# A change to a kernel

A Trainium2 kernel in raw Bass. Each change is traced through the code before it is run; then its result is given, and at the end why.

## The inputs

From the reference program:

~~~python
D_MODEL = 1024
BATCH = 1
SEQ = 512
DEPTH = 2
DEC_BATCH = 8
DEC_SEQ = 4
PAST_LEN = 4096
PAGE_SIZE = 128
POOL_WIDTH = 256
POOL_WINDOWS = (2, 4, 8, 16)
POOL_GROUPS = 4
POOL_GROUP_DIM = POOL_WIDTH // POOL_GROUPS
POOL_HIST = max(POOL_WINDOWS) - 1
CONV_WIDTH = 256
CONV_K = 31
CONV_HIST = CONV_K - 1
N_HEADS = 8
QK_NOPE = 64
QK_ROPE = 32
V_HEAD = 64
Q_LORA = 192
KV_LORA = 128
ROPE_BASE = 10000.0
Q_BLOCK = 128
SCONV_WIDTH = 256
SCONV_K = 3
SCONV_HIST = SCONV_K - 1
N_BRANCH = 4
IN_COLS = POOL_WIDTH + 2 * CONV_WIDTH + Q_LORA + KV_LORA + QK_ROPE + 3 * SCONV_WIDTH + N_BRANCH * D_MODEL
N_GROUPS = 4
EXPERTS_PER_GROUP = 4
N_EXPERTS = N_GROUPS * EXPERTS_PER_GROUP
TOP_K = 2
D_FF_EXPERT = 256
ALPHA = (2 * DEPTH) ** 0.25
BETA = (8 * DEPTH) ** -0.25
LN_EPS = 1e-5
RMS_EPS = 1e-6
kernel_name = 'hybrid_pool_conv_mla_shortconv_hmoe_step'
~~~

The reference program's inputs, by name, type and shape:

~~~text
x_prompt: float32 [1, 512, 1024]
x_sample: float32 [8, 4, 1024]
cache_ckv: float32 [2, 320, 128, 128]
cache_krope: float32 [2, 320, 128, 32]
state_pool: float32 [2, 8, 15, 256]
state_conv: float32 [2, 8, 30, 256]
state_sconv: float32 [2, 8, 2, 256]
page_table: int32 [8, 32]
ln1_g: float32 [2, 1024]
ln1_b: float32 [2, 1024]
ln2_g: float32 [2, 1024]
ln2_b: float32 [2, 1024]
w_in: float32 [2, 1024, 5984]
pool_w: float32 [2, 4, 64, 64]
pool_scale: float32 [2, 256]
conv_w: float32 [2, 31, 256]
conv_b: float32 [2, 256]
conv_ln_g: float32 [2, 256]
conv_ln_b: float32 [2, 256]
q_norm_g: float32 [2, 192]
kv_norm_g: float32 [2, 128]
w_uq: float32 [2, 192, 768]
w_uk: float32 [2, 128, 8, 64]
w_uv: float32 [2, 128, 8, 64]
sconv_w: float32 [2, 3, 256]
p_pool: float32 [2, 256, 1024]
p_conv: float32 [2, 256, 1024]
p_attn: float32 [2, 512, 1024]
p_sconv: float32 [2, 256, 1024]
w_o: float32 [2, 1024, 1024]
router_g: float32 [2, 1024, 4]
router_g_b: float32 [2, 4]
router_e: float32 [2, 1024, 16]
router_e_b: float32 [2, 16]
exp_w_gate: float32 [2, 16, 1024, 256]
exp_w_up: float32 [2, 16, 1024, 256]
exp_w_down: float32 [2, 16, 256, 1024]
~~~

## The kernel

This version passes the check below. Parts that the changes do not touch are left out, as marked.

~~~python
from contextlib import ExitStack
import concourse.bass as bass
from concourse import mybir
ALU = mybir.AluOpType
ACT = mybir.ActivationFunctionType
AX = mybir.AxisListType
F32 = mybir.dt.float32
I32 = mybir.dt.int32
P = 128
D = 1024
KD = D // P
SEQ = 512
DB = 8
# ... lines 14 to 18 left out
DEPTH = 2
PAGE = 128
NPAGE = 32
POOLW, POOLH = 256, 15
CONVW, CONVK, CONVH = 256, 31, 30
NH, NOPE, ROPE, VH = 8, 64, 32, 64
# ... lines 25 to 31 left out
NEG = -1e30
# ... lines 33 to 37 left out
SLOTS = 7
TAPS = CONVK + SCK
SLOT = 2048
LOADS = NPAGE // 8
PAIRS = LOADS // 2
# ... lines 43 to 50 left out
def due(k, sem, n):
    return sem, k.base.get(sem.num, 0) + n
class Chain:
    def __init__(self, k, engine, sem):
        self.k, self.engine, self.sem, self.n = k, engine, sem, 0
    def step(self, ins):
        ins.then_inc(self.sem, 1)
        self.n += 1
    def settle(self, behind=0):
        if self.n > behind:
            self.engine.wait_ge(*due(self.k, self.sem, self.n - behind))
def slot_ready(k, pe, pos):
    fills = sum(p % SLOTS == pos % SLOTS and p not in POS_SKIP for p in range(pos + 1)) + (pos % SLOTS == POS_QK)
    pe.wait_ge(*due(k, k.w_in[pos % SLOTS], 16 * fills))
def slot(k, pos, tiles, width):
    return k.ring[:, pos % SLOTS, 0:tiles * width].rearrange("p (k n) -> p k n", k=tiles)
def fill(k, sp, pos, tiles, width, src):
    before = [p for p in range(pos) if p not in POS_SKIP]
    last = [n for n, p in enumerate(before) if p % SLOTS == pos % SLOTS]
    if last:
        sp.wait_ge(*due(k, k.w_free, last[-1] + 1))
    sp.dma_start(slot(k, pos, tiles, width), src).then_inc(k.w_in[pos % SLOTS], 16)
POS_PROJ = 0
POS_QK = 6
POS_SKIP = (8, 9, 10)
# ... lines 76 to 94 left out
def load_start(k):
    nc = k.nc
    @nc_block(nc)
    def _(block):
# ... lines 99 to 107 left out
        def _(act):
# ... lines 109 to 115 left out
            act.dma_start(k.pages[:], pt.broadcast_to([P, DB * NPAGE])).then_inc(k.s_const, 16)
# ... lines 117 to 179 left out
A_WIDTH = [256] * 6 + [QL, KVL]
A_COLUMN = [C_POOL, C_A, C_B, C_SC, C_SC + SCW, C_SC + 2 * SCW, C_QA, C_KV]
A_ROWS = {("qa", 1): QL - P + ROPE}
# ... lines 183 to 214 stand in the diff
    if pos == POS_QK:
        both = slot(k, pos, KD, w + ROPE)
        sp.dma_start(both[:, :, 0:w], src[:, :, c:c + w]).then_inc(k.w_in[pos], 16)
        sp.dma_start(both[:, :, w:w + ROPE], src[:, :, C_KV + KVL:C_KV + KVL + ROPE]).then_inc(k.w_in[pos], 16)
# ... lines 219 to 223 left out
def first_rows(k, queue, l):
    d, one = k.d, bass.ds(l, 1)
    for name, at, n in ROWS:
        queue.dma_start(k.prow[at:at + n, :], d[name][one].rearrange("a (c p) -> (a c) p", p=P)).then_inc(k.s_prm, 16)
    for at, lo, n, out in ((40, 0, P, 0), (41, P, QL - P, 0), (41, 0, 2 * P - QL, QL - P)):
# ... lines 229 to 231 left out
def first_inputs(k, sp, l):
    d, one = k.d, bass.ds(l, 1)
# ... lines 234 to 240 left out
def project(k, l, n2):
    nc, d, ps = k.nc, k.d, k.ps
    @nc_block(nc)
    def _(block):
        @block.sync
        def _(sp):
            one = bass.ds(l, 1)
# ... lines 248 to 250 left out
            for pos in range(EARLY, SLOTS):
# ... lines 252 to 263 left out
            sp.dma_start(k.rbias[:, 0:NG], d["router_g_b"][one].broadcast_to([P, NG])).then_inc(k.s_prm2, 16)
            sp.dma_start(k.rbias[:, NG:NG + NE], d["router_e_b"][one].broadcast_to([P, NE])).then_inc(k.s_prm2, 16)
# ... lines 266 to 275 left out
        def _(act):
# ... lines 277 to 284 left out
            for u, (name, c, pos) in enumerate(A_UNITS):
# ... lines 286 to 295 left out
                elif name == "qa":
# ... lines 297 to 301 left out
                    last = nc.scalar.activation(k.qa[0:r, c], src[0:r], ACT.Identity, scale=k.prm[0:r, 40 + c:41 + c])
                    if c == 1:
                        last = nc.scalar.copy(k.qa[r:m, c], src[r:m])
# ... lines 305 to 385 left out
            t.then_inc(k.a_mm, 1)
        @block.vector
        def _(dve):
# ... lines 389 to 396 stand in the diff
            dve.wait_ge(*due(k, k.a_evac, 3))
            dve.wait_ge(*due(k, k.a_zero, 3))
            for c in range(2):
                for src, sums, view, t in ((k.up_p[:, c], k.wp, prompt, POOLH + SEQ), (k.up_s[:, c], k.ws, sample, POOLH + DS)):
                    last, step, i = src, 1, 0
                    for _ in range((2, 4)[c]):
                        lo = 64 if (c, i) in ((0, 1), (1, 3)) else 0
                        out = sums[i % 2]
                        ch.settle()
                        o, a, b = (x[lo:P, ..., s:e] for x, s, e in ((out, 2 * step - 1, t), (last, 2 * step - 1, t), (last, step - 1, t - step)))
                        ch.step(v.tensor_tensor(o, a, b, ALU.add))
                        keep = {(0, 0): 0, (0, 1): 64, (1, 2): 0, (1, 3): 64}.get((c, i))
                        if keep is not None:
                            ch.settle()
# ... lines 411 to 419 left out
                            ch.settle()
                            ch.step(v.tensor_tensor(dst, dst, u, ALU.subtract))
                        last, step, i = out, 2 * step, i + 1
# ... lines 423 to 427 left out
            ch.settle()
# ... lines 429 to 431 left out
            for tap in range(CONVK):
                for c in range(2):
                    for src, dst in zip(windows(k.glu_p, k.glu_s, c, tap), (prompt(k.y[:, c]), sample(k.y[:, c]))):
                        if tap == 0:
                            ch.step(v.tensor_scalar(dst, src, k.cw[:, c, 0:1], k.prm[:, 34 + c:35 + c], ALU.mult, ALU.add))
                        else:
                            ch.settle(3)
# ... lines 439 to 444 left out
            ch.settle()
            v.tensor_copy(k.stat[:, 0:1], k.prm[:, 32:33]).then_inc(k.a_done, 1)
            for tap in range(SCK):
                for c in range(2):
                    for src, dst in zip(windows(k.v_p, k.v_s, c, tap), (prompt(k.cv[:, c]), sample(k.cv[:, c]))):
                        if tap == 0:
                            ch.step(v.tensor_scalar(dst, src, k.sw[:, c, 0:1], None, ALU.mult))
                        else:
                            ch.settle(3)
                            ch.step(v.scalar_tensor_tensor(dst, src, k.sw[:, c, tap:tap + 1], dst, ALU.mult, ALU.add))
# ... lines 455 to 474 stand in the diff
B_AT = {name.split(":")[0]: n for n, name in enumerate(B_UNITS)}
HEADK = NOPE + ROPE
def b_taken(engine, upto):
    return sum(name.endswith(engine) for name in B_UNITS[:upto])
def attend(k, l):
    nc, d, ps = k.nc, k.d, k.ps
    TURNS = 4 * 4
    S, T, O = 0, 4, 6
    V, MISC = 6, 7
    BLOCKS = KVL // 32
    KEYS = 8 * 32
    fresh = ps[:, S, KEYS:2 * KEYS]
    def quadrant(b):
        return slice(32 * b, 32 * b + 32)
    def bank(name):
        return ps[:, 2 * (B_AT[name] % 4):2 * (B_AT[name] % 4) + 2, :]
    def both(name, m=P):
# ... lines 492 to 495 left out
    def _(block):
        @block.sync
        def _(sp):
            one = bass.ds(l, 1)
            sp.dma_start(d["new_pool_prompt"][one, 0].rearrange("a t c -> (a t) c"), k.tail[0:POOLH, 0, :]).then_inc(k.s_out, 16)
            sp.dma_start(d["new_conv_prompt"][one, 0].rearrange("a t c -> (a t) c"), k.tail[0:CONVH, 1, :]).then_inc(k.s_out, 16)
            sp.dma_start(d["new_sconv_prompt"][one, 0].rearrange("a t c -> (a t) c"), k.tail[0:SCH, 2, :]).then_inc(k.s_out, 16)
            for b in range(DB):
                h, r = b // 4, DS * (b % 4)
                for s, (out, a, z) in enumerate(((d["new_pool_sample"], POOLH - DS, POOLH), (d["new_conv_sample"], CONVH - DS, CONVH))):
                    sp.dma_start(out[one, b, a:z].rearrange("a t c -> (a t) c"), k.stail[r:r + DS, s, h, :]).then_inc(k.s_out, 16)
                sp.dma_start(d["new_sconv_sample"][one, b].rearrange("a t c -> (a t) c"), k.stail[r + DS - SCH:r + DS, 2, h, :]).then_inc(k.s_out, 16)
            sp.wait_ge(*due(k, k.b_A, b_taken("A", B_AT["ckvn"] + 1)))
            sp.wait_ge(*due(k, k.b_D, b_taken("D", B_AT["krn"] + 1)))
            for dst, full, part, w in ((d["new_ckv_prompt"], k.ckvn, None, KVL), (d["new_krope_prompt"], k.krn, None, ROPE)):
                for i in range(4):
                    sp.dma_start(dst[one, 0, i * P:(i + 1) * P].rearrange("a t c -> (a t) c"), full[:, i, :]).then_inc(k.s_out, 16)
# ... lines 513 to 530 stand in the diff
                nc.gpsimd.tensor_copy(k.k96[NOPE:HEADK, 4 * g:4 * g + 4].rearrange("p n (h t) -> p n h t", h=2), keys).then_inc(k.b_kk, 1)
# ... lines 532 to 553 stand in the diff
            s = nc.scalar
            def take(name):
                act.wait_ge(*due(k, k.b_mm, B_AT[name] + 1))
            def taken(ins):
                ins.then_inc(k.b_A, 1)
            def queries(i):
                take(f"qn{i}")
                for e in range(2):
                    t = s.copy(k.q96[0:NOPE, 2 * i + e], both(f"qn{i}")[NOPE * e:NOPE * e + NOPE])
# ... lines 563 to 567 left out
            taken(s.activation(k.rk[:], both("kss"), ACT.Sqrt, scale=1.0 / KVL, bias=k.eps[:, 1:2]))
# ... lines 569 to 578 left out
            taken(s.activation(k.rc[:], both("cvar"), ACT.Sqrt, scale=1.0 / CONVW, bias=k.eps[:, 0:1]))
# ... lines 580 to 584 left out
            for c in range(2):
                take(f"mix{c}")
                taken(s.activation(k.aa[:, c], both(f"mix{c}"), ACT.Identity, scale=k.prm[:, 32 + c:33 + c]))
# ... lines 588 to 599 left out
            for i in range(TURNS + 2):
                j = i - 2
                if j >= 0:
                    if j >= 1:
                        act.wait_ge(*due(k, k.c_v, j))
                    for e in range(2):
                        act.wait_ge(*due(k, k.c_t, 2 * j + e + 1))
                        s.copy(k.probT[:, e, 0:width(j)], ps[:, T + e, 0:width(j)]).then_inc(k.c_pt, 1)
                if i < TURNS:
                    act.wait_ge(*due(k, k.c_m, i + 1))
                    if i >= 3:
                        act.wait_ge(*due(k, k.c_t, 2 * (i - 2)))
# ... lines 612 to 617 left out
            act.wait_ge(*due(k, k.c_t, 2 * TURNS))
            for u in range(STEPS):
# ... lines 620 to 626 left out
                for g in range(2):
                    act.wait_ge(*due(k, k.d_pt, 2 * u + g + 1))
                    if u == 0:
                        act.wait_ge(*due(k, k.c_v, TURNS))
                    else:
                        act.wait_ge(*due(k, k.d_pv, 2 * u + g - 1))
                    s.copy(k.pT[:, g].rearrange("p j n -> p (j n)"), ps[:, T + g, :]).then_inc(k.d_ptc, 1)
        @block.vector
        def _(dve):
# ... lines 636 to 664 left out
            ch.settle()
# ... lines 666 to 668 left out
            ch.settle()
            for c in range(2):
                ch.step(v.tensor_tensor(k.yc[:, c], k.yc[:, c], k.rc[:], ALU.mult))
            ch.settle()
            v.tensor_copy(k.stat[:, 1:2], k.eps[:, 0:1]).then_inc(k.b_z, 1)
            for t in range(2):
                take(f"qr{t}")
                taken(v.tensor_copy(k.qr[:, t], both(f"qr{t}")))
            for t in range(2):
                take(f"rot{t}")
                taken(v.tensor_tensor((k.t1, k.t2)[t][:], both(f"rot{t}"), flat(k.sin), ALU.mult))
# ... lines 680 to 682 left out
            taken(v.tensor_tensor(k.qs.rearrange("p b (n t) -> p b n t", t=DS), bank("ql")[:, 0, 0:NH * 32].rearrange("p (n b t) -> p b n t", n=NH, t=DS),
                                  k.rq[:, 4:36].rearrange("p (b t) -> p b t", t=DS)[:, :, None, :].broadcast_to([P, DB, NH, DS]), ALU.mult))
            ch.settle()
# ... lines 686 to 696 left out
            ch.settle()
# ... lines 698 to 703 left out
            i = v.tensor_tensor(k.qrep[:, 4].rearrange("p b (n t) -> p b n t", n=NH), bank("qdr")[:, 0, 0:256].rearrange("p (n b t) -> p b n t", n=NH, t=DS),
                                k.rq[:, 4:36].rearrange("p (b t) -> p b t", t=DS)[:, :, None, :].broadcast_to([P, DB, NH, DS]), ALU.mult)
            taken(i)
            def divide(i):
                dve.wait_ge(*due(k, k.c_exp, 2 * i + 2))
                ch.step(v.reciprocal(k.rs[:, i, :], k.sm[:, i, :]))
                ch.settle()
                for e in range(2):
                    p = k.prob[:, i % 3, e, 0:width(i)]
                    v.tensor_scalar(p, p, k.rs[:, i, e:e + 1], None, ALU.mult).then_inc(k.c_on, 1)
            def block_keep(qb):
                dve.wait_ge(*due(k, k.c_v, 4 * qb + 4))
# ... lines 716 to 731 stand in the diff
                dve.wait_ge(*due(k, k.d_pv, 2 * u + 2))
                dve.wait_ge(*due(k, k.d_o, u + 1))
                v.scalar_tensor_tensor(k.outs[:, h, :], k.outs[:, h, :], k.fade[:, h, i:i + 1], ps[:, V, 0:P], ALU.mult, ALU.add).then_inc(k.d_o, 1)
                if i == LOADS - 1:
                    ch2.settle()
                    ch2.step(v.reciprocal(k.sums[:, h, 0:1], k.sums[:, h, 0:1]))
                    ch2.settle()
# ... lines 739 to 744 left out
            for i in range(TURNS):
# ... lines 746 to 748 left out
                ch.step(v.tensor_tensor(s[:, :, w - P:w], s[:, :, w - P:w], k.cmask[:, None, :].broadcast_to([P, 2, P]), ALU.add))
                ch.settle()
                ch.step(v.tensor_reduce(k.mx[:, i, :], s[:, :, 0:w], AX.X, ALU.max))
                ch.settle()
                v.tensor_scalar(k.nm[:, i, :], k.mx[:, i, :], k.nrq[:, i // 4:i // 4 + 1], None, ALU.mult).then_inc(k.c_m, 1)
                if i >= 1:
# ... lines 755 to 762 stand in the diff
            dve.wait_ge(*due(k, k.d_sn, 1))
            ch2.step(v.tensor_copy(k.maskT[:], fresh[:, 32:32 + HS]))
            ch2.settle()
            for h in range(2):
                ch2.step(v.tensor_tensor(k.sn[:, h, :], fresh[:, h * HS:(h + 1) * HS], k.maskT[:], ALU.add))
            ch2.settle()
            for h in range(2):
                ch2.step(v.reduce_max(k.mxs[:, h, 0:1], k.sn[:, h, :], AX.X))
            ch2.settle()
# ... lines 772 to 776 left out
            dve.wait_ge(*due(k, k.c_t, 2 * TURNS))
            for b in range(4):
                turn_rotary(1, b)
# ... lines 780 to 783 left out
            for u in range(STEPS):
                h, i = u // LOADS, u % LOADS
                dve.wait_ge(*due(k, k.d_s, u + 1))
                ch2.step(v.tensor_reduce(k.top[:, u:u + 1], ps[:, 0:4, 0:KEYS], AX.XY, ALU.max))
                ch2.settle()
                ch2.step(v.tensor_tensor(k.mxs[:, h, i + 1:i + 2], k.mxs[:, h, i:i + 1], k.top[:, u:u + 1], ALU.max))
                ch2.settle()
                v.tensor_scalar(k.nmx[:, h, i + 1:i + 2], k.mxs[:, h, i + 1:i + 2], -SCALE, None, ALU.mult).then_inc(k.d_m, 1)
                if u == 0:
                    dve.wait_ge(*due(k, k.d_pvn, 1))
                    v.tensor_copy(k.outs[:].rearrange("p h n -> p (h n)"), ps[:, V, 0:2 * P]).then_inc(k.d_o, 1)
                if u + 1 < STEPS:
# ... lines 796 to 800 left out
                ch2.settle()
                ch2.step(v.scalar_tensor_tensor(k.sums[:, h, 0:1], k.sums[:, h, 0:1], k.fade[:, h, i:i + 1], k.sums[:, h, i + 1:i + 2], ALU.mult, ALU.add))
                if u + 2 < STEPS:
                    for b in range(4):
                        turn_rotary(u + 2, b)
                    turn_keys(4 * u + 8)
                    turn_keys(4 * u + 9)
                if u == LOADS + 1:
                    finish(0)
            gather_values(STEPS - 1)
            finish(1)
        @block.tensor
        def _(pe):
# ... lines 814 to 900 left out
            def scores(i):
                qb, pair = i // 4, i % 4
# ... lines 903 to 908 left out
            def values(j):
                qb, pair = j // 4, j % 4
# ... lines 911 to 913 left out
                for b in range(qb + 1):
                    for e in range(2):
                        n = 2 * pair + e
                        t = m.matmul(ps[VH * e:VH * e + VH, O + qb % 2, pair * P:(pair + 1) * P], k.vh[:, b, n * VH:(n + 1) * VH],
                                     k.probT[:, e, b * P:(b + 1) * P], start=(b == 0), stop=(b == qb), skip_group_check=True)
                t.then_inc(k.c_v, 1)
            def turn(j):
                for e in range(2):
# ... lines 922 to 926 left out
                    t.then_inc(k.c_t, 1)
            def new_scores():
                pe.wait_ge(*due(k, k.c_exp, 2 * TURNS - 2))
                m.transpose(fresh[:, 32:32 + HS], k.nmask[0:HS, 0:4].rearrange("p b q -> p (b q)"), k.ident[0:HS, 0:HS])
                for h in range(2):
                    for b in range(4):
                        out = fresh[quadrant(b), h * HS:(h + 1) * HS]
# ... lines 934 to 936 left out
            def cache_scores(s):
                h = s // LOADS
                pe.wait_ge(*due(k, k.d_kr, 4 * s + 4))
                pe.wait_ge(*due(k, k.d_kc, 4 * s + 4))
                if s >= 1:
                    pe.wait_ge(*due(k, k.d_exp, s))
                else:
                    pe.wait_ge(*due(k, k.d_m, 2))
                    pe.wait_ge(*due(k, k.c_exp, 2 * TURNS))
                for c in range(BLOCKS + 1):
                    for i in range(4):
                        for b in range(4):
                            if c < BLOCKS:
                                keys = k.kT[quadrant(i), (4 * s + b) % TURNED, :].rearrange("p (j c n) -> p c j n", j=8, n=32)[:, c]
                            else:
                                keys = k.krT[s % 2][quadrant(i), b, :]
                            t = m.matmul(ps[quadrant(b), i, 0:KEYS], k.qrep[quadrant(i), c, 4 * h + b, :], keys,
# ... lines 954 to 962 left out
            def cache_values(s, g):
                pe.wait_ge(*due(k, k.d_ptc, 2 * s + g + 1))
# ... lines 965 to 971 stand in the diff
                pe.wait_ge(*due(k, k.d_fin, h + 1))
                m.transpose(ps[:, MISC, 0:P], k.outs[:, h, :], k.ident[:]).then_inc(k.d_ft, 1)
            for i in range(TURNS + 3):
                if i < TURNS:
# ... lines 976 to 978 left out
                if 0 <= i - 2 < TURNS:
                    turn(i - 2)
                if i == TURNS:
# ... lines 982 to 989 left out
            for h in range(2):
                for b in range(4):
                    t = m.matmul(ps[quadrant(b), V, h * P:(h + 1) * P], k.pnT[0:HS, h, quadrant(b)], k.ckvs[0:HS, h, :], start=True, stop=True, skip_group_check=True)
            t.then_inc(k.d_pvn, 1)
            for s in range(STEPS):
                if s + 1 < STEPS:
# ... lines 996 to 1000 left out
                if s == LOADS:
# ... lines 1002 to 1011 left out
def merge(k, l):
    nc, d, ps = k.nc, k.d, k.ps
# ... lines 1014 to 1031 left out
    def _(block):
# ... lines 1033 to 1136 left out
        def _(dve):
# ... lines 1138 to 1160 left out
            v.tensor_tensor(t1, x12, x11, ALU.subtract).then_inc(k.e_x, 1)
            weight_sum(0, 0)
            dve.wait_ge(*due(k, k.e_x, 1))
            v.tensor_tensor(t2, x22, t1, ALU.subtract).then_inc(k.e_x, 1)
            weight_sum(0, 1)
            v.tensor_tensor(t3, x22, x12, ALU.subtract).then_inc(k.e_x, 1)
            weight_sum(0, 2)
            dve.wait_ge(*due(k, k.e_x, 2))
            v.tensor_tensor(t4, x21, t2, ALU.subtract).then_inc(k.e_x, 1)
# ... lines 1170 to 1222 left out
    nc.scalar.activation(x if out is None else out, x, ACT.Identity, scale=k.rn[0:r, i, 0:1], bias=k.rn[0:r, i, 1:2]).then_inc(s.z, 1)
def experts(k, l, n1, n2):
    nc, d, ps = k.nc, k.d, k.ps
# ... lines 1226 to 1228 left out
    last = l == DEPTH - 1
# ... lines 1230 to 1234 left out
        at = set_of(g) * WSET
# ... lines 1236 to 1243 left out
    def _(block):
        @block.sync
        def _(sp):
            one = bass.ds(l, 1)
            sp.wait_ge(*due(k, k.s_out, 16 * (3 + 3 * DB + 8 + 4)))
# ... lines 1249 to 1252 left out
            if l:
                for n, name in enumerate(("ln2_g", "ln2_b")):
                    sp.dma_start(k.lnq[:, n, :], d[name][bass.ds(l - 1, 1)].broadcast_to([P, D])).then_inc(k.m_ln2, 16)
            for n, name in enumerate(("ln1_g", "ln1_b")):
                sp.dma_start(k.lnp[:, n, :], d[name][one].broadcast_to([P, D])).then_inc(k.m_ln, 16)
# ... lines 1258 to 1286 left out
            if last:
                sp.wait_ge(*due(k, k.m_dn, max(place(g) for g in USES if set_of(g) == WSETS) + 1))
                for n, name in enumerate(("ln2_g", "ln2_b")):
                    sp.dma_start(k.lnp[:, n, :], d[name][one].broadcast_to([P, D])).then_inc(k.m_ln2, 16)
# ... lines 1291 to 1314 left out
        def _(pool):
# ... lines 1316 to 1326 left out
            def gather(t):
                at = bass.IndirectOffsetOnAxis(ap=k.ids[:, ORDER[t], 0:1], axis=0)
                pool.indirect_dma_start(k.xg[:, t % 2, :], None, k.x1_rows, at, bounds_check=N - 1, oob_is_err=False).then_inc(k.g_in[t % 2], 16)
            def scatter(t):
                at = bass.IndirectOffsetOnAxis(ap=k.ids[:, ORDER[t], 1:2], axis=0)
                pool.indirect_dma_start(k.y_rows, at, k.out[:, t % 2, :], None, bounds_check=2 * N - 1, oob_is_err=False).then_inc(k.y_out[t % 2], 16)
# ... lines 1333 to 1375 left out
        def _(pe):
# ... lines 1377 to 1427 left out
            both = k.both.rearrange("p i e -> p (i e)")
# ... lines 1429 to 1576 left out
        def _(dve):
            v = nc.vector
            ch = Chain(k, dve, k.m_chain)
            def step(ins):
                ch.step(ins)
                ch.settle()
# ... lines 1583 to 1617 left out
            v.tensor_tensor(k.ge[:], gl, spread(k.gm, T5), ALU.subtract).then_inc(k.m_r, 1)
# ... lines 1619 to 1639 left out
            v.tensor_tensor(k.e2[:], b2, b1, ALU.subtract).then_inc(k.m_r, 1)
# ... lines 1641 to 1644 left out
            v.tensor_tensor(k.seen[:, 5, :], k.seen[:, 4, :], k.both[:, 4, :], ALU.add).then_inc(k.m_hot, 1)
# ... lines 1646 to 1677 left out
            for n in range(2):
                ch.settle()
                v.tensor_tensor(k.here[:, n], k.iota_p[:, None, :].broadcast_to([P, 5, P]),
                                k.sloti[:, n, :, None].broadcast_to([P, 5, P]), ALU.is_equal).then_inc(k.m_slot, 1)
# ... lines 1682 to 1685 left out
            v.tensor_scalar(k.ids.rearrange("p t c -> p c t"), back[:, 0:2, :], float(LOST), None, ALU.add).then_inc(k.m_ids, 1)
            step(v.tensor_copy(k.wt[:], back[:, 2, :]))
            step(v.tensor_scalar(k.none[:], k.which[:], NE - 0.5, float(1 << 20), ALU.is_ge, ALU.mult))
            step(v.scalar_tensor_tensor(k.which[:], k.which[:], float(P), k.none[:], ALU.mult, ALU.add))
# ... lines 1690 to 1731 left out
            if not last:
                turned(3, KD // 2)
                turned(4, KD // 2)
            if last:
                x = k.x1[0:TOKENS[4][1], 4, :]
                dve.wait_ge(*due(k, k.m_ln2, 16 * 4))
                dve.wait_ge(*due(k, n2.z, 5))
                step(v.tensor_tensor(x, x, k.lnp[0:TOKENS[4][1], 0, :], ALU.mult))
# ... lines 1740 to 1747 stand in the diff
    pool.sem_clear(range(first, first + len(k.pool_sems)))
def forget_experts(k, pool):
    first = k.pool_sems[0].num
    pool.dma_reset(range(first, first + len(k.pool_sems)))
    pool.sem_clear(range(first, first + len(k.pool_sems)))
class Tiles:
    pass
def build(nc, dram):
# ... lines 1756 to 1758 left out
    with ExitStack() as ctx:
        ctx.enter_context(nc.allow_non_contiguous_dma(reason="small parameters, features onto partitions"))
        def sb(name, shape, dt=F32):
# ... lines 1762 to 1768 stand in the diff
        k.ring = stream[:, 0:SLOTS * SLOT].rearrange("p (s n) -> p s n", s=SLOTS)
        k.ident, k.ones, k.rot = sb("ident", [P, P]), sb("ones", [P, P]), sb("rot", [P, P])
# ... lines 1771 to 1778 stand in the diff
        k.prm, taps = k.par[:, 0:43], k.par[:, 43:43 + 2 * TAPS].rearrange("p (c t) -> p c t", c=2)
        k.cw, k.sw = taps[:, :, 0:CONVK], taps[:, :, CONVK:TAPS]
        k.fifth = sb("fifth", [P, 4352])
        k.wuqn = k.fifth[:, 0:1024].rearrange("p (t n) -> p t n", t=2)
        k.wuqr = k.fifth[:, 1024:1536].rearrange("p (t n) -> p t n", t=2)
        k.wuk = k.fifth[:, 1536:2048]
        k.tail = k.fifth[0:CONVH, 2048:2816].rearrange("p (s n) -> p s n", s=3)
        k.stail = k.fifth[0:HS, 2816:4352].rearrange("p (s h n) -> p s h n", s=3, h=2)
        k.wuv, k.poolw = sb("wuv", [P, NH * VH]), sb("poolw", [P, 2, P])
        k.router, k.rbias = sb("router", [P, KD, NG + NE]), sb("rbias", [P, NG + NE])
        k.stat = sb("stat", [P, 2])
        at = 0
# ... lines 1791 to 1803 left out
        at = 0
# ... lines 1805 to 1809 left out
        at = shared
        k.lat = take(NH, 2, HS)
        at = shared + 4 * 2 * HN
        k.cc = take(4, 2, HN)
        queries = at
        at = shared + 4 * 2 * HN
        k.q96, k.k96 = take(NH, 2, HN), take(NH, 512)
        k.vh, k.qs, _, k.krnew = take(4, 512), take(DB, 32), take(2, P), take(2, HS)
        k.qrep = k.fifth[:, 0:5 * DB * 32].rearrange("p (c b n) -> p c b n", c=5, b=DB)
# ... lines 1819 to 1821 left out
        at = work + 3 * 2 * 512 + 2 * 512 + 4 * 32
        k.rqp, k.nrq, k.rq = take(4), take(4), take(36)
        at = queries + 4 * 2 * HN
        k.sqc, k.rk, k.rc = take(2, 2, HN), take(2, HN), take(2, HN)
        at = work - 2 * 2 * HN - DB * 32 - 2 * P - 2 * HS
        k.sqq = take(2, 2, HN)
        at = shared
        k.up_p, k.up_s = take(2, POOLH + SEQ), take(2, DB, POOLH + DS)
        k.wp, k.ws = [take(POOLH + SEQ) for _ in range(2)], [take(DB, POOLH + DS) for _ in range(2)]
        k.glu_p, k.glu_s = take(2, CONVH + SEQ), take(2, DB, CONVH + DS)
        k.v_p, k.v_s = take(2, SCH + SEQ), take(2, DB, SCH + DS)
# ... lines 1833 to 1836 left out
        assert at <= work - 2 * 2 * HN - DB * 32 - 2 * P - 2 * HS
        at = early
        k.hpool, k.hconv, k.hsc, k.prow, k.crow = take(256), take(2, 256), take(256), take(P), take(256)
        at = work
        k.prob, k.probT = take(3, 2, 512), take(2, 512)
        k.mx, k.nm, k.sm, k.rs = (take(16, 2) for _ in range(4))
        at = work
        kr1, k.prob2, last, k.pT = take(4, 256), take(1024), take(1024), take(2, 4, P)
        at = work + 3 * 2 * 512 + 2 * 512 + 4 * 32 + 4 + 4 + 36
        k.mxs, k.nmx, k.sums, k.fade, k.top = take(2, 5), take(2, 5), take(2, 5), take(2, 4), take(STEPS)
        at = queries
        k.kT, more = take(TURNED, 1024), take(2, 1024)
        assert at <= work - DB * 32 - 2 * P - 2 * HS
        at = shared + NH * 2 * HS
# ... lines 1851 to 1859 stand in the diff
        at = queries
        early = take(2, KD // 2, HN)
        assert at <= queries + 4 * 2 * HN
        k.xsum = [early[:, 0], early[:, 1], late[:, 0], late[:, 1]]
        k.wsets = space[:, 0:WSETS * WSET]
        at = WSETS * WSET - STREAM
        k.lnp = take(2, D)
        assert at <= queries + 4 * 2 * HN
        at = queries + 4 * 2 * HN
        k.h, k.hT, k.sgf, k.out = take(2, FF), take(2, 2, P), take(2, FF), take(2, D)
        assert at <= queries + 4 * 2 * HN + KD * 2 * HN
        at = queries + 4 * 2 * HN
        k.cmp, k.here, k.into, k.sent = take(MORE, NE), take(2, 5, P), take(10, TILES), take(2, 5, 3, TILES)
        at = queries + 4 * 2 * HN + KD * 2 * HN
        k.x1 = take(5, D)
        at = queries + 4 * 2 * HN + 2 * FF + 2 * 2 * P + 2 * FF + 2 * D
# ... lines 1876 to 1880 left out
        k.both, k.addr, k.far, k.none = take(5, NE), take(5, NE), take(5, NE), take(MORE)
# ... lines 1882 to 1887 left out
        assert WSETS * WSET - 10 * D >= SLOTS * SLOT
        k.lnq = space[:, 5 * SLOT:6 * SLOT].rearrange("p (c n) -> p c n", c=2)
        k.seen, k.run = sb("seen", [P, 6, NE]), sb("run", [P, 2, 8 + NE])
        k.valid, k.before = sb("valid", [P, 5]), sb("before", [P, P])
        k.first_e, k.iota_u, k.more_e, k.wrow = sb("first_e", [P, NE]), sb("iota_u", [P, MORE]), sb("more_e", [P, NE]), sb("wrow", [P, 1])
        k.iota_p, k.iota_t, k.bits = sb("iota_p", [P, P]), sb("iota_t", [P, TILES]), sb("bits", [P, 3], I32)
        k.sloti, k.tile_i = sb("sloti", [P, 2, 5], I32), sb("tile_i", [P, 2, 5], I32)
        k.over = sb("over", [P, NE], I32)
        k.wids, k.ids = sb("wids", [P, MORE], I32), sb("ids", [P, TILES, 2], I32)
        k.meta = sb("meta", [P, 2, 5, 3])
        k.x_rows = nc.dram_tensor("x_rows", [N, D], F32, kind="Internal").ap()
        k.x1_rows = nc.dram_tensor("x1_rows", [N, D], F32, kind="Internal").ap()
        k.y_rows = nc.dram_tensor("y_rows", [2 * N, D], F32, kind="Internal").ap()
        k.gate_table = d["exp_w_gate"].rearrange("l e (p k) n -> (l e p) (k n)", k=KD)
# ... lines 1902 to 1909 stand in the diff
        def layer(name, count):
            k.per_layer.append((sem(name), count))
            return k.per_layer[-1][0]
        k.s_const, k.s_set, k.s_xt, k.s_xc, k.s_idx, k.s_rows, k.z_out = sem("s_const"), sem("s_set"), sem("s_xt"), sem("s_xc"), sem("s_idx"), sem("s_rows"), sem("z_out")
        k.s_x = [sem(f"s_x{i}") for i in range(5)]
        k.w_free = layer("w_free", 38)
        k.s_hist, k.s_prm, k.s_prm2, k.s_out, k.s_kept = layer("s_hist", 64), layer("s_prm", 224), layer("s_prm2", 224), layer("s_out", 624), layer("s_kept", 32)
        k.a_mm, k.a_evac, k.a_zero, k.a_done, k.a_chain = layer("a_mm", 19), layer("a_evac", 19), layer("a_zero", 5), layer("a_done", 2), layer("a_chain", 176)
        k.b_mm, k.b_A, k.b_D, k.b_sq = layer("b_mm", 28), layer("b_A", 17), layer("b_D", 11), layer("b_sq", 3)
        k.b_yc, k.b_z, k.b_qn, k.b_ckv, k.b_kr = layer("b_yc", 2), layer("b_z", 1), layer("b_qn", 2), layer("b_ckv", 1), layer("b_kr", 3)
        k.b_qr, k.b_kk, k.b_chD = layer("b_qr", 2), layer("b_kk", 2), layer("b_chD", 63)
        k.c_s, k.c_t, k.c_v, k.c_m, k.c_exp = sem("c_s"), sem("c_t"), sem("c_v"), sem("c_m"), sem("c_exp")
        k.c_on, k.c_pt, k.c_ct, k.c_cc = sem("c_on"), sem("c_pt"), sem("c_ct"), sem("c_cc")
        k.d_sn, k.d_kr, k.d_kc, k.d_s, k.d_m, k.d_exp = layer("d_sn", 1), layer("d_kr", 32), layer("d_kc", 32), layer("d_s", 8), layer("d_m", 10), layer("d_exp", 8)
        k.d_fade, k.d_pt, k.d_ptc, k.d_pv, k.d_o = layer("d_fade", 8), layer("d_pt", 16), layer("d_ptc", 16), layer("d_pv", 16), layer("d_o", 9)
# ... lines 1925 to 1934 left out
        k.m_pos, k.m_slot, k.m_back, k.m_ids, k.m_ln2 = layer("m_pos", 1), layer("m_slot", 2), layer("m_back", 1), layer("m_ids", 1), sem("m_ln2")
# ... lines 1936 to 1939 left out
        k.w_gu = [layer(f"w_gu{i}", 32 * loads[i]) for i in range(WSETS)] + [k.s_x[4], k.s_x[0]]
        k.w_dn = [layer(f"w_dn{i}", 16 * loads[i]) for i in range(WSETS)] + [k.s_x[1], k.s_xc]
        for i in (WSETS, WSETS + 1):
# ... lines 1943 to 1950 stand in the diff
        k.prompt_sems = [k.c_s, k.c_t, k.c_v, k.c_m, k.c_exp, k.c_on, k.c_pt, k.c_ct, k.c_cc]
        n1, n2 = Tiles(), Tiles()
        n1.mv, n1.sd, n1.rs, n1.z, n1.x = (layer(f"n1_{name}", 5) for name in ("mv", "sd", "rs", "z", "x"))
        n1.t, n1.c, n1.r, n1.st = layer("n1_t", 5), layer("n1_c", 5), layer("n1_r", 5), k.pool_sems[16]
# ... lines 1955 to 1970 left out
INS = ['x_prompt', 'x_sample', 'cache_ckv', 'cache_krope', 'state_pool', 'state_conv', 'state_sconv', 'page_table',
# ... lines 1972 to 1974 left out
OUTS = [('y_prompt', (1, SEQ, D)), ('y_sample', (DB, DS, D)),
# ... lines 1976 to 1978 left out
        ('new_ckv_sample', (DEPTH, DB, DS, KVL)), ('new_krope_sample', (DEPTH, DB, DS, ROPE)),
        ('new_pool_sample', (DEPTH, DB, POOLH, POOLW)), ('new_conv_sample', (DEPTH, DB, CONVH, CONVW)),
        ('new_sconv_sample', (DEPTH, DB, SCH, SCW))]
def constants():
    import numpy as np
    f = np.float32
    past = PAGE * NPAGE
# ... lines 1986 to 2002 left out
    cmask = np.where(i[:, None] >= i[None, :], f(0), f(NEG)).astype(f)
# ... lines 2004 to 2008 left out
    row = np.zeros((P, 13), f)
# ... lines 2010 to 2030 left out
~~~

## The check

Each version is built for the chip and then run in the instruction-level simulator with its race detector on. The run must end, and the outputs must be finite and agree with the reference within bounds. A version can fail by a data race, a semaphore race, a deadlock, NaN or inf, wrong values, a read of memory that it has not written, or a refusal by the build. The simulator fills memory that was never written with NaN and refuses most reads of bytes that still belong to an earlier tile. The race detector takes semaphore waits and drains, with what follows from them, as order. Queue order serves between TensorE's matmuls and transposes, except in the row-tile case below; on another engine it does not order a compute instruction's write after an earlier compute instruction's read, whatever the distance. It also counts as data races, when nothing orders them, two engines on one PSUM bank and 32-partition quadrant, reads included; two matmuls from different row tiles of one tiling mode into one bank and quadrant; and two Pool instructions in which different Q7 cores both read or both write the same 16 partitions, the cores being counted from each operand's start partition. A wait on an engine's compute instruction covers its earlier compute instructions. Most reads of SBUF or PSUM bytes last written under another tensor's name are refused, padding included.

## Change 1, to the kernel above

~~~diff
--- before.py
+++ after.py
@@ -183,32 +183,41 @@
 def first_index(k, dve):
     nc = k.nc
     v = nc.vector
+    ch = Chain(k, dve, k.s_idx)
     dve.wait_ge(*due(k, k.s_const, 16 * 10))
-    both = k.idxf.rearrange("p (n e) -> p n e", e=2)
+    quads = k.idxf.rearrange("p (n e) -> p n e", e=4)
     for q in range(8):
-        pages = k.pages[:].rearrange("p (n q e) -> p n q e", q=8, e=2)[:, :, q, :]
-        mine = k.pick[:, q:q + 1, None].broadcast_to([P, DB * PAIRS, 2])
+        pages = k.pages[:].rearrange("p (n q e) -> p n q e", q=8, e=4)[:, :, q, :]
+        mine = k.pick[:, q:q + 1, None].broadcast_to([P, DB, 4])
         if q == 0:
-            v.tensor_tensor(both, pages, mine, ALU.mult).then_inc(k.s_idx, 1)
+            ch.step(v.tensor_tensor(quads, pages, mine, ALU.mult))
         else:
-            v.tensor_tensor(k.idxt.rearrange("p (n e) -> p n e", e=2), pages, mine, ALU.mult).then_inc(k.s_idx, 1)
-            dve.wait_ge(*due(k, k.s_idx, 2 * q))
-            v.tensor_tensor(k.idxf[:], k.idxf[:], k.idxt[:], ALU.add).then_inc(k.s_idx, 1)
-            dve.wait_ge(*due(k, k.s_idx, 2 * q + 1))
-    page, late, at = k.idxt[:, 0:DB * PAIRS], k.idxt[:, 16:17], k.idxt[:, 17:20]
-    v.tensor_scalar(late, k.row[:, 0:1], 8.0, None, ALU.is_ge).then_inc(k.s_idx, 1)
-    v.tensor_tensor(page, both[:, :, 1], both[:, :, 0], ALU.subtract).then_inc(k.s_idx, 1)
-    dve.wait_ge(*due(k, k.s_idx, 17))
-    v.scalar_tensor_tensor(page, page, late, both[:, :, 0], ALU.mult, ALU.add).then_inc(k.s_idx, 1)
-    v.scalar_tensor_tensor(at[:, 0:1], late, -8.0, k.row[:, 0:1], ALU.mult, ALU.add).then_inc(k.s_idx, 1)
-    dve.wait_ge(*due(k, k.s_idx, 19))
-    v.tensor_scalar(at[:, 1:2], at[:, 0:1], 2.0, None, ALU.mult).then_inc(k.s_idx, 1)
-    v.tensor_scalar(at[:, 2:3], at[:, 0:1], 2.0, 1.0, ALU.mult, ALU.add).then_inc(k.s_idx, 1)
-    dve.wait_ge(*due(k, k.s_idx, 21))
-    v.tensor_scalar(k.idxr[:], page, 8.0, at[:, 0:1], ALU.mult, ALU.add).then_inc(k.s_idx, 1)
+            ch.step(v.tensor_tensor(k.idxt.rearrange("p (n e) -> p n e", e=4), pages, mine, ALU.mult))
+            ch.settle()
+            ch.step(v.tensor_tensor(k.idxf[:], k.idxf[:], k.idxt[:], ALU.add))
+            ch.settle()
+    diff, late, at = k.idxt[:, 0:24].rearrange("p (n e) -> p n e", e=3), k.idxt[:, 24:27], k.idxt[:, 27:32]
+    page = quads[:, :, 0]
+    for e in range(3):
+        ch.step(v.tensor_scalar(late[:, e:e + 1], k.row[:, 0:1], 4.0 * (e + 1), None, ALU.is_ge))
+    ch.step(v.tensor_tensor(diff, quads[:, :, 1:4], quads[:, :, 0:3], ALU.subtract))
+    ch.settle()
+    for e in range(3):
+        ch.step(v.scalar_tensor_tensor(page, diff[:, :, e], late[:, e:e + 1], page, ALU.mult, ALU.add))
+        ch.settle()
+    ch.step(v.tensor_tensor(at[:, 0:1], late[:, 0:1], late[:, 1:2], ALU.add))
+    ch.settle()
+    ch.step(v.tensor_tensor(at[:, 1:2], at[:, 0:1], late[:, 2:3], ALU.add))
+    ch.settle()
+    ch.step(v.scalar_tensor_tensor(at[:, 2:3], at[:, 1:2], -4.0, k.row[:, 0:1], ALU.mult, ALU.add))
+    ch.settle()
+    ch.step(v.tensor_scalar(at[:, 3:4], at[:, 2:3], 2.0, None, ALU.mult))
+    ch.step(v.tensor_scalar(at[:, 4:5], at[:, 2:3], 2.0, 1.0, ALU.mult, ALU.add))
+    ch.settle()
+    ch.step(v.tensor_scalar(k.idxr[:], page, 4.0, at[:, 2:3], ALU.mult, ALU.add))
     for e in range(2):
-        v.tensor_scalar(k.idx.rearrange("p (n e) -> p n e", e=2)[:, :, e], page, 16.0, at[:, 1 + e:2 + e], ALU.mult, ALU.add).then_inc(k.s_idx, 1)
-    v.tensor_scalar(k.before[:], k.cmask[:], 0.5 * NEG, None, ALU.is_lt).then_inc(k.s_idx, 1)
+        ch.step(v.tensor_scalar(k.idx.rearrange("p (n e) -> p n e", e=2)[:, :, e], page, 8.0, at[:, 3 + e:4 + e], ALU.mult, ALU.add))
+    ch.step(v.tensor_scalar(k.before[:], k.cmask[:], 0.5 * NEG, None, ALU.is_lt))
 def projection(k, sp, l, pos):
     w, c = A_WIDTH[pos], A_COLUMN[pos]
     src = rows(k.d["w_in"], l, KD)
@@ -389,8 +398,8 @@
             ch = Chain(k, dve, k.a_chain)
             v = nc.vector
             if l:
-                v.tensor_scalar(k.idx[:], k.idx[:], float(k.n_pool * PAGE // 8), None, ALU.add).then_inc(k.s_idx, 1)
-                v.tensor_scalar(k.idxr[:], k.idxr[:], float(k.n_pool * PAGE // 16), None, ALU.add).then_inc(k.s_idx, 1)
+                v.tensor_scalar(k.idx[:], k.idx[:], float(k.n_pool * PAGE // 16), None, ALU.add).then_inc(k.s_idx, 1)
+                v.tensor_scalar(k.idxr[:], k.idxr[:], float(k.n_pool * PAGE // 32), None, ALU.add).then_inc(k.s_idx, 1)
                 v.tensor_scalar(k.wrow[:], k.wrow[:], float(NE * P), None, ALU.add).then_inc(k.s_idx, 1)
             else:
                 first_index(k, dve)
@@ -455,20 +464,18 @@
             ch.settle()
             v.tensor_tensor(k.dd[:], k.dd[:], k.cv[:], ALU.mult).then_inc(k.a_done, 1)
 STEPS = 8
-UNITS = 4 * STEPS
-KEEP = 15
-AHEAD = 12
+WIDE = 2 * STEPS
+KEEP = 8
+AHEAD = 6
 TURNED = 6
 def load_keys(k, pool, u):
-    s, b = u // 4, u % 4
-    row = (4 * (s // LOADS) + b) * LOADS + s % LOADS
+    p, b = u // 4, u % 4
+    row = (4 * (p // PAIRS) + b) * PAIRS + p % PAIRS
     at = bass.IndirectOffsetOnAxis(ap=k.idx[:, row:row + 1], axis=0)
     pool.indirect_dma_start(k.ckv[u % KEEP], None, k.ckv_table, at).then_inc(k.c_in[u % KEEP], 16)
-def load_rotary(k, pool, p, b):
-    c = (p % 2) * 4 + b
-    row = (4 * (p // PAIRS) + b) * PAIRS + p % PAIRS
-    at = bass.IndirectOffsetOnAxis(ap=k.idxr[:, row:row + 1], axis=0)
-    pool.indirect_dma_start(k.ckr[c], None, k.kr_table, at).then_inc(k.c_inr[c], 16)
+def load_rotary(k, pool, h, b):
+    at = bass.IndirectOffsetOnAxis(ap=k.idxr[:, 4 * h + b:4 * h + b + 1], axis=0)
+    pool.indirect_dma_start(k.ckr[b], None, k.kr_table, at).then_inc(k.c_inr[b], 16)
 B_UNITS = (["krr:D", "kro:D", "qss:A", "kss:A", "cmean:D", "wuk:A", "qn0:A", "qn1:A", "cvar:A", "qn2:A", "qn3:A", "qr0:D", "qr1:D",
             "rot0:D", "rot1:D", "ql:D", "mix0:A", "mix1:A", "qrep:A"] + [f"kn{i}:A" for i in range(4)]
            + ["vv0:D", "vv1:A", "ckvn:A", "krn:D", "qdr:D"])
@@ -513,18 +520,18 @@
             for dst, part in ((d["new_ckv_sample"], k.ckvs), (d["new_krope_sample"], k.krs)):
                 for h in range(2):
                     sp.dma_start(dst[one, 4 * h:4 * h + 4].rearrange("a b t c -> (a b t) c"), part[0:HS, h, :]).then_inc(k.s_out, 16)
-            sp.wait_ge(*due(k, k.d_pv, 2 * (STEPS - 2) + 2))
+            sp.wait_ge(*due(k, k.d_pv, 2 * (STEPS - 3) + 2))
             fill_branch(k, l, sp, 0, 0)
         @block.gpsimd
         def _(pool):
             for b in range(4):
-                load_rotary(k, pool, 0, b)
+                if b < 3:
+                    load_rotary(k, pool, 0, b)
                 load_keys(k, pool, b)
             pool.wait_ge(*due(k, k.b_kr, 1))
             pool.wait_ge(*due(k, k.b_ckv, 1))
             pool.wait_ge(*due(k, k.b_z, 1))
             for b in range(4):
-                pool.wait_ge(*due(k, k.c_inr[b], 16))
                 pool.wait_ge(*due(k, k.c_in[b], 16))
             for g in range(2):
                 keys = prompt(k.krp[NOPE:HEADK])[:, None].broadcast_to([ROPE, 4, 2, HP])
@@ -532,22 +539,18 @@
             pool.wait_ge(*due(k, k.b_kk, 2))
             pool.wait_ge(*due(k, k.b_mm, B_AT["kn3"] + 1))
             for u in range(4, AHEAD):
-                if u >= 8:
-                    load_rotary(k, pool, 1, u - 8)
                 load_keys(k, pool, u)
                 pool.wait_ge(*due(k, k.c_in[u], 16))
-            pool.wait_ge(*due(k, k.c_t, 2 * TURNS))
+            pool.wait_ge(*due(k, k.s_out, 16 * (3 + 3 * DB + 8 + 4)))
+            load_rotary(k, pool, 0, 3)
+            load_keys(k, pool, KEEP - 2)
+            pool.wait_ge(*due(k, k.c_v, TURNS))
             load_keys(k, pool, KEEP - 1)
-            pool.wait_ge(*due(k, k.c_v, TURNS))
-            for u in range(AHEAD, KEEP - 1):
-                load_keys(k, pool, u)
-            for u in range(KEEP, UNITS):
-                if u in (KEEP, KEEP + 8):
-                    pair = 2 + (u - KEEP) // 8
-                    pool.wait_ge(*due(k, k.d_kr, 8 * (pair - 1)))
-                    for b in range(4):
-                        load_rotary(k, pool, pair, b)
-                pool.wait_ge(*due(k, k.d_pv, 2 * ((u - KEEP) // 4) + 2))
+            pool.wait_ge(*due(k, k.d_kr, 4 * LOADS))
+            for b in range(4):
+                load_rotary(k, pool, 1, b)
+            for u in range(KEEP, WIDE):
+                pool.wait_ge(*due(k, k.d_pv, 4 * (u // 4 - 1)))
                 load_keys(k, pool, u)
         @block.scalar
         def _(act):
@@ -716,16 +719,17 @@
                 v.tensor_copy(columns4(k.cc, qb), ps[:, O + qb % 2, :].rearrange("p (i n) -> p i n", i=4)).then_inc(k.c_cc, 1)
             ch2 = Chain(k, dve, k.d_chain)
             def turn_rotary(s, b):
-                c = (s // 2 % 2) * 4 + b
                 if s >= 2:
                     dve.wait_ge(*due(k, k.d_s, s - 1))
-                dve.wait_ge(*due(k, k.c_inr[c], 16 * (s // 4 + 1)))
-                v.transpose(k.krT[s % 2][:, b, :], k.ckr[c][:, KEYS * (s % 2):KEYS * (s % 2) + KEYS]).then_inc(k.d_kr, 1)
+                dve.wait_ge(*due(k, k.c_inr[b], 16 * (s // LOADS + 1)))
+                v.transpose(k.krT[s % 2][:, b, :], k.ckr[b][:, KEYS * (s % LOADS):KEYS * (s % LOADS) + KEYS]).then_inc(k.d_kr, 1)
             def turn_keys(u):
                 if u >= TURNED:
                     dve.wait_ge(*due(k, k.d_s, (u - TURNED) // 4 + 1))
-                dve.wait_ge(*due(k, k.c_in[u % KEEP], 16 * (u // KEEP + 1)))
-                v.transpose(k.kT[:, u % TURNED, :], k.ckv[u % KEEP]).then_inc(k.d_kc, 1)
+                s, b = u // 4, u % 4
+                wide = 4 * (s // 2) + b
+                dve.wait_ge(*due(k, k.c_in[wide % KEEP], 16 * (wide // KEEP + 1)))
+                v.transpose(k.kT[:, u % TURNED, :], k.ckv[wide % KEEP][:, 1024 * (s % 2):1024 * (s % 2) + 1024]).then_inc(k.d_kc, 1)
             def gather_values(u):
                 h, i = u // LOADS, u % LOADS
                 dve.wait_ge(*due(k, k.d_fade, u + 1))
@@ -755,8 +759,8 @@
                     divide(i - 1)
                 if i % 4 == 3 and i >= 7:
                     block_keep(i // 4 - 1)
-                if 4 <= i < 8:
-                    turn_rotary(0, i - 4)
+                if 8 <= i < 12:
+                    turn_rotary(0, i - 8)
             divide(TURNS - 1)
             turn_keys(0)
             turn_keys(1)
@@ -965,7 +969,8 @@
                 pe.wait_ge(*due(k, k.d_o, s + 1))
                 for j in range(4):
                     for b in range(4):
-                        t = m.matmul(ps[quadrant(b), V, 0:P], k.pT[:, g, j, quadrant(b)], k.ckv[(4 * s + b) % KEEP][:, (4 * g + j) * P:(4 * g + j + 1) * P],
+                        at = 1024 * (s % 2) + (4 * g + j) * P
+                        t = m.matmul(ps[quadrant(b), V, 0:P], k.pT[:, g, j, quadrant(b)], k.ckv[(4 * (s // 2) + b) % KEEP][:, at:at + P],
                                      start=(g == 0 and j == 0), stop=(g == 1 and j == 3), skip_group_check=True)
                 t.then_inc(k.d_pv, 1)
             def finish(h):
@@ -1740,8 +1745,8 @@
                 v.tensor_tensor(x, x, k.lnp[0:TOKENS[4][1], 1, :], ALU.add).then_inc(k.m_y, 1)
 def forget_caches(k, pool):
     for i in range(KEEP):
-        pool.wait_ge(*due(k, k.c_in[i], 16 * len(range(i, UNITS, KEEP))))
-    for i in range(2 * 4):
+        pool.wait_ge(*due(k, k.c_in[i], 32))
+    for i in range(4):
         pool.wait_ge(*due(k, k.c_inr[i], 32))
     first = k.pool_sems[0].num
     pool.dma_reset(range(first, first + len(k.pool_sems)))
@@ -1762,7 +1767,7 @@
             return ctx.enter_context(nc.sbuf_tensor(name, shape, dt))
         k.ps = ctx.enter_context(nc.psum_tensor("ps", [P, 8, 512], F32))
         k.xT = sb("xT", [P, KD, 2, HN])
-        STREAM = max(SLOTS * SLOT, AHEAD * 10 * P)
+        STREAM = 15 * 8 * P
         ARENA = 22528
         space = sb("space", [P, STREAM + ARENA])
         stream, arena = space[:, 0:STREAM], space[:, STREAM:STREAM + ARENA]
@@ -1771,8 +1776,8 @@
         k.rotrep, k.sel = sb("rotrep", [P, P]), sb("sel", [P, 4 * P])
         k.cos, k.sin, k.pcnt = sb("cos", [P, N]), sb("sin", [P, N]), sb("pcnt", [P, 2, 2, HN])
         k.cmask, k.nmask = sb("cmask", [P, P]), sb("nmask", [HS, DB, 32])
-        k.row, k.pages, k.idx = sb("row", [P, 1 + 4 + 8]), sb("pages", [P, DB * NPAGE], I32), sb("idx", [P, DB * LOADS], I32)
-        k.idxr = sb("idxr", [P, DB * PAIRS], I32)
+        k.row, k.pages, k.idx = sb("row", [P, 1 + 4 + 8]), sb("pages", [P, DB * NPAGE], I32), sb("idx", [P, DB * PAIRS], I32)
+        k.idxr = sb("idxr", [P, DB], I32)
         k.idxf, k.idxt, k.pick = sb("idxf", [P, DB * LOADS]), sb("idxt", [P, DB * LOADS]), k.row[:, 5:13]
         k.rank = k.row[:, 1:5]
         k.eps, k.par = sb("eps", [P, 2]), sb("par", [P, 44 + 2 * TAPS])
@@ -1851,9 +1856,9 @@
         kr0, k.outs, k.pnT, k.maskT, k.sn, k.pn = take(4, 256), take(2, P), take(2, P), take(HS), take(2, HS), take(2, HS)
         assert at <= shared + 4 * 2 * HN
         k.krT = [kr0, kr1]
-        k.ckv = [stream[:, i * 8 * P:(i + 1) * 8 * P] for i in range(AHEAD)] + [more[:, 0], more[:, 1], last]
-        rotary = stream[:, AHEAD * 8 * P:AHEAD * 10 * P].rearrange("p (c n) -> p c n", c=6)
-        k.ckr = [rotary[:, i, :] for i in range(6)] + [sb("ckr6", [P, 512])[:], k.fifth[:, 1280:1792]]
+        places = [stream[:, i * 16 * P:(i + 1) * 16 * P] for i in (4, 5, 0, 1, 2, 3)]
+        k.ckv = places + [k.fifth[:, 2304:4352], more.rearrange("p c n -> p (c n)")]
+        k.ckr = [stream[:, (12 + i) * 8 * P:(13 + i) * 8 * P] for i in range(3)] + [k.fifth[:, 1280:2304]]
         at = queries + 4 * 2 * HN
         k.merged, k.sg = take(KD, 2, HN), take(2, 2, 2, HN)
         k.part, k.spare, late = take(3, HN), take(4 * P), take(2, KD // 2, HN)
@@ -1902,8 +1907,8 @@
         k.up_table = d["exp_w_up"].rearrange("l e (p k) n -> (l e p) (k n)", k=KD)
         k.down_table = d["exp_w_down"].rearrange("l e (p j) n -> (l e p) (j n)", j=2)
         k.n_pool = d["cache_ckv"].shape[1]
-        k.ckv_table = d["cache_ckv"].rearrange("l n (r j) c -> (l n r) (j c)", j=8)
-        k.kr_table = d["cache_krope"].rearrange("l n (r j) c -> (l n r) (j c)", j=16)
+        k.ckv_table = d["cache_ckv"].rearrange("l n (r j) c -> (l n r) (j c)", j=16)
+        k.kr_table = d["cache_krope"].rearrange("l n (r j) c -> (l n r) (j c)", j=32)
         def sem(name):
             return ctx.enter_context(nc.semaphore(name))
         k.base, k.per_layer = {}, []
@@ -1943,8 +1948,8 @@
             k.per_layer += [(k.w_gu[i], 32 * loads[i]), (k.w_dn[i], 16 * loads[i])]
         k.w_in = [layer(f"w_in{i}", n) for i, n in enumerate((112, 96, 96, 96, 112, 96, 112))]
         k.c_in = [sem(f"c_in{i}") for i in range(KEEP)]
-        k.c_inr = [sem(f"c_inr{i}") for i in range(2 * 4)]
-        k.pool_sems = k.c_in + k.c_inr
+        k.c_inr = [sem(f"c_inr{i}") for i in range(4)]
+        k.pool_sems = k.c_in + k.c_inr + [sem(f"more{i}") for i in range(5)]
         assert [s.num for s in k.pool_sems] == list(range(k.c_in[0].num, k.c_in[0].num + len(k.pool_sems)))
         k.g_in, k.y_out = k.pool_sems[0:2], k.pool_sems[2:4]
         k.o_in = [k.pool_sems[4 + 2 * i:6 + 2 * i] for i in range(WSETS + 2)]
~~~

### Trace

1. Hunks in order.
 - `first_index`: four pages per group instead of two, `Chain` on `s_idx`; `idxf`, `idxt`, `idxr`, `idx`.
 - `project`: layer offsets `n_pool*PAGE//16` and `//32`.
 - Constants WIDE=16, KEEP=8, AHEAD=6; `load_keys`, `load_rotary`.
 - Sync: `fill_branch` gate drops from `d_pv` 14 to 12. Pool: new load order and waits.
 - DVE: `turn_rotary`, `turn_keys`, and rotary turns moved to i=8..11. PE: `cache_values` operand.
 - `forget_caches`: waits of 32.
 - `build`: STREAM, index sizes, `ckv`/`ckr` places, table views, `c_inr` of 4, five `more` semaphores.

2. Index arithmetic. `pages` has 256 entries = 8·8·4, so n=8=DB, and `quads` is 32 = 8·4. `pick` chooses q. The old code subtracted 8 once from a row that it split at 8, then used 8 sub-rows, so `row[:,0]` runs 0..15. New: late = row≥4, ≥8, ≥12. Row 13 gives page = q0+(q1−q0)+(q2−q1)+(q3−q2) = q3 and at2 = 13−12 = 1. Row 5 gives q1 and 1. `idxr` = 4·page+at2, and 128/32 = 4 rows per page. `idx` = 8·page+2·at2+e, and 128/16 = 8. The layer offsets match the same table heights.

3. Does the chain order every dependency? `diff` reads `quads` and is settled before `page` is rewritten; each of the three `page` updates is settled. `idxt` is reused after the settle of the last add. `diff` 0:24, `late` 24:27 and `at` 27:32 are disjoint and fit in 32. `s_idx` began at 0 here, since the old first wait was for 2 after two increments. It now ends at 15+3+1+3+1+1+1+2+1+2+1 = 31 instead of 25. No printed wait outside these lines names it; any wait in left-out lines cannot be checked.

4. Do keys, rotary and values name the same tokens? A wide row holds 16·128 = 2048 elements, a rotary row 32·32 = 1024. Step s in a half, i=s%4: keys come from table row 2·at+i//2 at 1024·(s%2), tokens 8i..8i+7 of the 32. Rotary takes 256·i, also tokens 8i..8i+7. Values use `at = 1024*(s%2)+...` in the same tile. Row index: p=3, b=2 gives (4+2)·2+1 = 13, and `idx` has 16 columns. `idxr` uses 4h+b ≤ 7 of 8. The pairing holds.

5. Places. Stream is 15·1024 = 15360, as before. Tiles 0..5 take ring slots 4,5,0,1,2,3 (0..12287); `ckr[0..2]` take 12288..15359. `ckr[3]` is fifth 1280:2304, `ckv[6]` is fifth 2304:4352, `ckv[7]` is `more`, exactly 2048. `qrep` is fifth 0:1280 and touches none. The names stay `space` and `fifth`, and shapes match the gathered rows.

6. Does `ckv[6]` land on live `tail`/`stail`? They are sources of output DMAs counted on `s_out`: 3+3·8+8+4 = 39, i.e. 624, the declared layer count. Pool waits for all 624 before both new fifth loads. The Trainium skill's DMA page says only the full increment proves the transfers are finished, and here all are required at once. `ckr[3]` also covers part of `wuqr` and all of `wuk`. Pool has already waited `b_mm` ≥ `kn3`+1, which lies after qr0, qr1, wuk, ql and qrep; the units after it are vv, ckvn, krn and qdr. Their operands are partly left out, but `vv` has `wuv` elsewhere and the old `ckr[7]` used 1280:1792 under the same wait. This closes.

7. Does `ckv[7]` overwrite `vh`? The arena places `more` at queries+6144, over the tail of `k96` and over `vh`. `load_keys(k, pool, KEEP - 1)` follows `wait c_v, TURNS`, the completion of the last `values`, with the scores issued earlier on TensorE. Ordered.

8. Early loads into slots 4,5 and 14336:15360 are new at block start. Projection positions 4,5 filled slots 4,5 and are used in the project block; the ring ends at 14336. Printed attend weights are in `fifth`, `wuv`, `poolw`. No printed reader of those stream bytes exists early in attend. Some left-out arena views could matter, but nothing printed shows it.

9. Reload ordering. Wide 8..11 wait `d_pv` 4, i.e. values of steps 0 and 1. Scores(1) precede these and waited `d_kc` 8, so both halves of tiles 0..3 are turned. Wide 12..15 wait `d_pv` 8, i.e. steps 2,3; tiles 4..7 are finished. Rotary h=1 waits `d_kr` 16: all turns of s=0..3 done. Waiters for 16 on `c_in`/`c_inr` have thus passed before the second +16. No semaphore race.

10. Can the wider tiles deadlock? First: turning s=0,1 needs wide 0..3, loaded unconditionally. `turn_rotary(0,3)` at i=11 needs `ckr[3]`, which needs `s_out`, fed before the turns; not by DVE's turn loop. Step 2 keys need wide 4..7, with tile 7 behind `c_v`=16, again independent of cache steps. Middle: DVE at u=2 wants units 16,17 (wide 8,9, count 32). These need values(1), issued on PE after scores(2), which needs `d_kr` 12 (turned at u=0) and units 8..11. Units 10,11 wait `d_s` 2, satisfied by iteration 1; their call sites are left out. Values(1) waits `d_o` 2, whose gather(0) call is also left out but precedes the single trailing gather(7). Later: u=4 wants wide 12,13, needing values(3), behind scores(4) with units up to 19; `turn_keys(19)` waits `d_s` 4, reached by u=3. Rotary s=4 at u=2 needs `d_kr` 16, reached at u=1. No cycle.

11. Sync's lower gate. At `d_pv` 12 steps 0..5 are done. Steps 6,7 hold wide 12..15 in slots 2,3, fifth and `more`, so slots 4,5,0,1 are free. Slot 6 holds `ckr[0]`,`ckr[1]`. `turn_rotary(7)` is only proved complete by scores(7), which comes after values(5) on PE, so slot 6 is not proven free. Which slots does `fill_branch(k, l, sp, 0, 0)` write? Its body is left out. The `w_in` counts 7,6,6,6,7,6,7 fit positions 0..46 less 8,9,10, plus the double fill at 6. The branch fills then begin at position 11, slot 4, then 12, slot 5. The old code kept slot 0 busy through step 7, so at most 4,5,6 are written. Position 13 would be a race; two fills would be clean. The place order 4,5 first leaves exactly these free. The print does not settle it, and shows no write to slot 6.

12. Semaphores and clearing. `pool_sems` has 8+4+5 = 17 entries; the highest printed index is 16 (`n1.st`). Creation is consecutive, so the assert holds. Each `c_in` gets two loads and each `c_inr` two: 32 in `forget_caches` is exact.

13. Remaining spots. `krT[0]` is turned later than before (i=8..11), still before `cache_scores(0)` waits `d_kr` 4. The removed pool wait on `c_inr` was not the reader's wait; DVE has its own. SBUF shrinks, since `ckr6` is gone. Transposes keep 1024 and 256 columns.

14. Weighing: indices, token pairing, reload gates and semaphore totals close. The riskiest new access is `ckv[6]` over `tail` and `stail`, closed by the pool's `s_out` wait for 39 transfers. The residual doubt is the extent of `fill_branch` against slot 6. A pass is forecast.

Verdict before the run: it passes the check (chance of passing: 81 in 100).

### Result

The version passed the check. It also gave the right result on a Trainium2 chip.

## Why change 1 passed

A near version failed with a data race:

~~~text
RaceCondition: Single-core race (core 0)
READ(space) without proper synchronization with prior op WRITE(space) that updates c_inr3 to 16, but this READ only waited on c_inr3 >= 0. The prior op is SDMA packets on SWDGE queue 0 (qPoolDynamic) engines 0,1,2,3,4,5,6,7,8,9,10,11,12,13,14,15 (#6 on engine 0).
Prior Instruction I-1104 :  PL DMACopy out=[dt.float32@space_set+35392:[[37888, 128], [1, 1024]]] in=[dt.float32@in_cache_krope_set:[[1024, 2560], [1, 1024]], dt.int32@idxr_set+3:[[8, 128], [1, 1]], R[Pool_last_index_1102]] queue=qPoolDynamic mode=Copy oob_is_err=True cce_op=AluOpType.bypass single_packet=False ant_dge_precooked=False  update:S[c_inr3]+=16
[cut]
~~~

From that version to this one:

~~~diff
--- before.py
+++ after.py
@@ -526,5 +526,6 @@
         def _(pool):
             for b in range(4):
-                load_rotary(k, pool, 0, b)
+                if b < 3:
+                    load_rotary(k, pool, 0, b)
                 load_keys(k, pool, b)
             pool.wait_ge(*due(k, k.b_kr, 1))
@@ -532,5 +533,4 @@
             pool.wait_ge(*due(k, k.b_z, 1))
             for b in range(4):
-                pool.wait_ge(*due(k, k.c_inr[b], 16))
                 pool.wait_ge(*due(k, k.c_in[b], 16))
             for g in range(2):
@@ -543,4 +543,5 @@
                 pool.wait_ge(*due(k, k.c_in[u], 16))
             pool.wait_ge(*due(k, k.s_out, 16 * (3 + 3 * DB + 8 + 4)))
+            load_rotary(k, pool, 0, 3)
             load_keys(k, pool, KEEP - 2)
             pool.wait_ge(*due(k, k.c_v, TURNS))
@@ -759,6 +760,6 @@
                 if i % 4 == 3 and i >= 7:
                     block_keep(i // 4 - 1)
-                if 4 <= i < 8:
-                    turn_rotary(0, i - 4)
+                if 8 <= i < 12:
+                    turn_rotary(0, i - 8)
             divide(TURNS - 1)
             turn_keys(0)
@@ -1857,6 +1858,6 @@
         k.krT = [kr0, kr1]
         places = [stream[:, i * 16 * P:(i + 1) * 16 * P] for i in (4, 5, 0, 1, 2, 3)]
-        k.ckv = places + [k.fifth[:, 2048:4096], more.rearrange("p c n -> p (c n)")]
-        k.ckr = [stream[:, (12 + i) * 8 * P:(13 + i) * 8 * P] for i in range(3)] + [last]
+        k.ckv = places + [k.fifth[:, 2304:4352], more.rearrange("p c n -> p (c n)")]
+        k.ckr = [stream[:, (12 + i) * 8 * P:(13 + i) * 8 * P] for i in range(3)] + [k.fifth[:, 1280:2304]]
         at = queries + 4 * 2 * HN
         k.merged, k.sg = take(KD, 2, HN), take(2, 2, 2, HN)
~~~

The easiest place to break is `ckr[3]`. It sits at `k.fifth[:, 1280:2304]`, over part of `wuqr`, all of `wuk` and the first 256 columns of `tail`. Before `load_rotary(k, pool, 0, 3)` Pool waits for `b_mm` to reach `B_AT["kn3"] + 1`, past every unit whose name points to those weights; the matmul operands themselves are left out. It then waits for all 39 `s_out` transfers (624), so `tail` and `stail` have been read. `ckv[6]` moved to 2304:4352, so the two do not overlap.

The near version put `ckr[3]` in `last` and loaded it at block start. I-1104 fits: it reads `idxr_set+3`, updates `c_inr3` and writes `space` from 35392. `last` starts 2048 elements into the work area, on the bytes of `prob[:, 2]`. The message shows a read of `space` with no order after that write. The reader is cut. It is likely an early attend instruction on left-out arena views, because `turn_rotary` waits on `c_inr` and Pool waited on it before the `k96` copies. In the kernel before the change, `last` was a cache tile loaded only after `c_t` reached `2 * TURNS`.

The deciding rule comes from the message and the check: a compute instruction's access to bytes that a DMA writes must be ordered with that DMA by waits or drains and what follows from them, either the DMA after the access or the access after the DMA's completion. The Trainium skill's DMA page agrees that the full increment is what proves data landed.

The trace in hindsight. The forecast was right. Step 6 decided it: the `s_out` wait for 39 transfers and the `b_mm` wait guard both loads into `fifth`. Recounted: `s_idx` ends at 31, there are 17 pool semaphores, and `more` starts at queries+6144. Step 8 leaned on left-out arena views, step 10 on left-out call sites of `turn_keys` and `gather_values`, and step 11 on the unprinted body of `fill_branch`. The pass settles for the simulator the doubt about slot 6, and shows no cycle at the left-out call sites. The right result on a chip is reported separately.

To carry over. When an early DMA destination moves onto shared arena or weight bytes, list every earlier and concurrent user of those exact bytes. Check that the load waits for their last reads, and that later users wait for the load's completion count.
